# A change to a kernel

A Trainium2 kernel in raw Bass. Each change is traced through the code before it is run; then its result is given, and at the end why.

## The inputs

From the reference program:

~~~python
D_MODEL = 1024
BATCH = 1
SEQ = 512
DEPTH = 2
ROPE_THETA = 500000.0
NORM_EPS = 1e-6
Q_BLOCK = 128
MLA_HEADS = 8
MLA_NOPE_DIM = 64
MLA_ROPE_DIM = 32
MLA_QK_DIM = MLA_NOPE_DIM + MLA_ROPE_DIM
MLA_V_DIM = 64
MLA_Q_RANK = 384
MLA_KV_RANK = 256
CONV_CH = 512
CONV_WIDTH = 31
NSA_HEADS = 8
NSA_KV_GROUPS = 2
NSA_HEAD_DIM = 64
NSA_ROPE_DIM = NSA_HEAD_DIM // 4
NSA_N_BRANCH = 3
CMP_BLOCK = 32
CMP_STRIDE = 16
CMP_HIDDEN = 128
SLC_BLOCK = 64
SLC_TOP_N = 16
WINDOW = 512
NSA_Q_BLOCK = 64
FORCED_BLOCK_SCORE = 1e6
N_MIXERS = 3
D_FF = 4 * D_MODEL
IN_SPLITS = (
    MLA_Q_RANK,
    MLA_KV_RANK,
    MLA_ROPE_DIM,
    2 * CONV_CH,
    NSA_HEADS * NSA_HEAD_DIM,
    2 * NSA_N_BRANCH * NSA_KV_GROUPS * NSA_HEAD_DIM,
    NSA_N_BRANCH * NSA_HEADS,
    N_MIXERS * D_MODEL,
)
D_IN = sum(IN_SPLITS)
SPLIT_IDX = tuple(int(v) for v in np.cumsum(IN_SPLITS)[:-1])
CHUNK = 64
HEAD_DIM = 64
H_SPARSE = 8
H_FOX = 8
H_IDX = 8
D_IDX = 64
TOPK_MAX = 256
D_FF_2 = 2816
def setup_inputs(seed=0):
    out = dict(first_inputs(seed))
    for name, value in second_inputs(seed + 1).items():
        if name != "x":
            out[name + "_2"] = value
    return out
def setup_inputs(seed=0):
    import zlib
    import numpy as np
    out = dict(_drawn_inputs(seed))
    spreads = {}
    factors = {'g_mix': 6.67,
     'g_cq': 8.0,
     'g_ckv': 8.0,
     'g_q_mla': 8.0,
     'g_k_mla': 8.0,
     'b_glu': 8.0,
     'b_dw': 8.0,
     'g_conv_ln': 7.523,
     'b_conv_ln': 8.0,
     'b_conv_out': 8.0,
     'pe_cmp_k': 8.0,
     'pe_cmp_v': 4.383,
     'g_q_nsa': 8.0,
     'g_k_nsa': 8.0,
     'g_ffn': 3.004,
     'mod_b_2': 3.553,
     'norm1_g_2': 5.742,
     'norm2_g_2': 4.446,
     'conv_b_2': 8.0,
     'final_g_2': 2.706}
    for name, (base, spread) in spreads.items():
        noise = np.random.default_rng([zlib.crc32(name.encode()), seed]).standard_normal(out[name].shape)
        drawn = base * np.exp(spread * noise) if base else spread * noise
        out[name] = jnp.asarray(drawn.astype(out[name].dtype))
    for name, factor in factors.items():
        out[name] = (out[name] * factor).astype(out[name].dtype)
    return out
~~~

## The kernel

This version passes the check below. Parts that the changes do not touch are left out, as marked.

~~~python
from contextlib import ExitStack, contextmanager, nullcontext
import numpy as np
import concourse.bass as bass
from concourse import mybir
F32 = mybir.dt.float32
F32R = mybir.dt.float32r
BF16 = mybir.dt.bfloat16
I32 = mybir.dt.int32
ALU = mybir.AluOpType
ACT = mybir.ActivationFunctionType
AX = mybir.AxisListType.X
P = 128
T = 512
# ... lines 14 to 16 left out
DEPTH = 2
EPS = 1e-6
NEG = -1e30
NH, DH = 8, 64
MQK, MNOPE, MROPE = 96, 64, 32
QRANK, KVRANK = 384, 256
CONV_CH, TAPS = 512, 31
# ... lines 24 to 31 left out
C1 = {}
# ... lines 33 to 35 left out
    C1[name] = n
# ... lines 37 to 49 left out
    at, off = {}, 0
    for name, w in spec:
        at[name] = off
# ... lines 53 to 70 left out
NARENA = n
# ... lines 72 to 76 left out
def clear_all(pool, sems):
    numbers = sorted(s.num for s in sems)
    first = numbers[0]
    for n, after in zip(numbers, numbers[1:] + [None]):
        if after != n + 1:
            pool.sem_clear(range(first, n + 1))
            first = after
@contextmanager
def stage(m, names):
    ctx = ExitStack()
    m.parity = 1 - m.parity
    sems = [ctx.enter_context(m.nc.semaphore(f"{s}_{m.parity}")) for s in names.split()]
    with m.nc.Block() as block:
        if m.used:
            @block.gpsimd
            def _(pool):
                clear_all(pool, m.used[1])
        yield block, sems
    if m.used:
        m.used[0].close()
    m.used = (ctx, sems)
# ... lines 98 to 123 left out
def load_ahead(sp, m, c, done, j):
    sp.wait_ge(done, j)
    sp.dma_start(slab(m, c), m.wstream[chunk_flat(m, c) + RING]).then_inc(m.landed[c % RING], 16)
def load_ahead_loop(sp, m, base, done, iters, body, beside=None):
    with loop(sp, iters) as i:
        for j in range(body):
            if beside:
                beside(i, j)
            sp.wait_ge(done, i * body + j + 1)
            sp.dma_start(slab(m, base + j), m.wstream[m.layer * m.per_layer + i * body + (m.stream_base + base + j + RING)])\
                .then_inc(m.landed[(base + j) % RING], 16)
def weights_hi(act, m, base, i, j, body, chunk_done, hi_ready, at=None):
    at = j if at is None else at
# ... lines 137 to 143 left out
def high_ahead(act, m, base, count, chunk_done=None, split=None):
# ... lines 145 to 155 left out
def weights_lo(pool, m, base, i, j, body, hi_ready, lo_ready, at=None):
# ... lines 157 to 174 left out
def split_source_hi(act, m, source, make, made, src_hi):
    for k in range(KD):
        if make:
            act.wait_ge(made, k + 1)
        if make and make[1]:
            m.nc.scalar.activation(m.a_hi[:, k, :], source(k), ACT.Identity, bias=make[1](k)).then_inc(src_hi, 1)
        else:
            split_hi(m, k, source(k)).then_inc(src_hi, 1)
def split_source_lo(dve, m, source, make, made, src_hi, src_lo):
# ... lines 184 to 186 left out
    for k in range(KD):
# ... lines 188 to 191 left out
        else:
            split_lo(m, k, source(k)).then_inc(src_lo, 1)
# ... lines 194 to 198 left out
def split_pass(pe, m, base, i, j, body, bank, hi_ready, lo_ready, p, fresh=None):
# ... lines 200 to 232 left out
def split_products(pe, m, base, i, j, body, bank, hi_ready, lo_ready, fresh=None):
# ... lines 234 to 256 left out
class Beside:
    NAMES = "fill_done fill_hi fill_lo fill_out"
    def __init__(self, m, base, outs, bank, sems):
        self.m, self.base, self.outs, self.count = m, base, outs, len(outs)
        self.banks = [m.ps[:, b, :] for b in ((bank,) if isinstance(bank, int) else bank)]
        self.done, self.hi_ready, self.lo_ready, self.out = sems
    def bank(self, j):
        return self.banks[j % len(self.banks)]
    def begin(self, pe):
        pe.sem_inc(self.done, 1)
# ... lines 267 to 272 left out
    def low(self, pool, n):
        j, half = divmod(n, 2)
        if j < self.count:
            part = slice(half * (CHUNK // 2), (half + 1) * (CHUNK // 2))
            pool.wait_ge(self.hi_ready, j + 1)
            self.m.nc.gpsimd.tensor_tensor(self.m.w_lo[:, j % 2, part], slab(self.m, self.base + j)[:, part],
                                           self.m.w_hi[:, j % 2, part].bitcast(F32), ALU.subtract).then_inc(self.lo_ready, 1)
    def product(self, pe, n):
        j, p = divmod(n, 3)
        if j < self.count:
# ... lines 283 to 293 left out
            if p == 2:
                mm.then_inc(self.done, 1)
    def ahead(self, act):
        high_ahead(act, self.m, self.base, self.count, self.done)
    def copy_out(self, act, j):
# ... lines 299 to 321 stand in the diff
    for n in range(begin, end):
        c, k = divmod(n, TAPS + 1)
        total, source, out = m.ps[:, (7, 3)[k % 2], :], m.conv_in[:, c, k:k + T], m.conv[:, c, :]
        back = 1 if k == TAPS else 2
        if n >= back:
            dve.wait_ge(tapped, n - back + 1)
        if k == TAPS:
            nc.vector.tensor_tensor(out, out, m.ps[:, 3, :], ALU.add).then_inc(tapped, 1)
        elif k == 0:
            nc.vector.tensor_scalar(total, source, w[:, c, 0:1], m.param("b_dw", 4)[:, c:c + 1], ALU.mult, ALU.add).then_inc(tapped, 1)
        elif k == 1:
            nc.vector.tensor_scalar(total, source, w[:, c, 1:2], None, ALU.mult).then_inc(tapped, 1)
# ... lines 334 to 340 stand in the diff
    with stage(m, "chunk_done hi_ready lo_ready made src_hi src_lo act_evac dve_evac " + extra) as (block, (
            chunk_done, hi_ready, lo_ready, made, src_hi, src_lo, act_evac, dve_evac, *side)):
        counters = {"act": act_evac, "dve": dve_evac}
        if squares:
            squared, added = side[0:2]
# ... lines 346 to 348 left out
        def _(sp):
            load_ahead_loop(sp, m, base, lo_ready, iters, body,
                            beside=sync_side and (lambda i, j: sync_side(sp, i, j, *side)))
# ... lines 352 to 418 left out
def down_stage(m, base, blocks, update, run=None):
# ... lines 420 to 426 left out
    with stage(m, "chunk_done hi_ready lo_ready src_hi src_lo mod_added updated squared added finished") as (block, (
# ... lines 428 to 454 left out
        def products(pe, i, h, first, last):
# ... lines 456 to 501 left out
        def _(act):
            def cut(i, h):
# ... lines 504 to 526 left out
        def _(dve):
            def cut(i, h):
# ... lines 529 to 565 left out
def refined_rsqrt(m, dve, step, done, v, root, out, tmp):
    nc = m.nc
    nc.vector.reciprocal(out, root).then_inc(step, 1)
    dve.wait_ge(step, done + 1)
    nc.vector.tensor_tensor(tmp, v, out, ALU.mult).then_inc(step, 1)
    dve.wait_ge(step, done + 2)
    nc.vector.tensor_tensor(tmp, tmp, out, ALU.mult).then_inc(step, 1)
    dve.wait_ge(step, done + 3)
    nc.vector.tensor_scalar(tmp, tmp, -0.5, 1.5, ALU.mult, ALU.add).then_inc(step, 1)
    dve.wait_ge(step, done + 4)
# ... lines 576 to 655 left out
def in_turn(pool, cut, made):
    made.then_inc(cut[0], 1)
    cut[1] += 1
    pool.wait_ge(cut[0], cut[1])
def stacked_query(m, pool, out, source, half, cut):
    rows, other = slice(half, half + 64), slice(64 - half, 128 - half)
    in_turn(pool, cut, m.nc.gpsimd.tensor_copy(m.r(out)[rows, :], source[rows, :]))
    in_turn(pool, cut, m.nc.gpsimd.tensor_tensor(m.r(out)[other, :], source[rows, :], m.r(out)[rows, :].bitcast(F32), ALU.subtract))
def stacked_keys(m, pool, high, low, source, half, cut):
    rows = source[half:half + 64, :]
    for n in (half, 64 - half):
# ... lines 667 to 679 stand in the diff
        @block.sync
        def _(sp):
            for u in range(NU):
                if u % 3 == 1:
                    fill.load(sp, u // 3)
        def rows(j):
            return slice(64 * (j % 2), 64 * (j % 2) + 64)
        def other(j):
            return slice(64 - 64 * (j % 2), 128 - 64 * (j % 2))
        @block.tensor
# ... lines 690 to 695 stand in the diff
                    for qt, c in parts:
                        w = P * (qt + 1)
                        o = m.ps[:, bank, c:c + w]
                        products = terms(j, b)
                        for n_, (q, k) in enumerate(products):
                            mm = nc.tensor.matmul(o, q[:, qt * P:(qt + 1) * P], k[:, 0:w], start=(n_ == 0), stop=(n_ == len(products) - 1))
                    mm.then_inc(scores, 1)
            def turn(u):
                pe.wait_ge(exped, 3 * u + 3)
                for g, (bank, parts) in enumerate(PT_BANKS):
                    if u:
                        pe.wait_ge(lo_out, 3 * u - 2 + g)
                    for kt, c in parts:
                        for qt in range(kt, TT):
# ... lines 710 to 712 left out
            def product(u):
                j, b = divmod(u, nb)
                if u:
                    pe.wait_ge(o_out, u)
# ... lines 717 to 722 left out
                mm.then_inc(pv_done, 1)
# ... lines 724 to 741 left out
        def _(dve):
            def rowmax(u):
                for g, (bank, parts) in enumerate(SCORE_BANKS):
                    dve.wait_ge(scores, 3 * u + g + 1)
# ... lines 746 to 749 left out
                    r.then_inc(maxed, 1)
            def lows(u):
                for g, (bank, parts) in enumerate(PT_BANKS):
                    at, w = PT_SPAN[bank]
                    dve.wait_ge(hi_out, 3 * u + g + 1)
                    nc.vector.tensor_tensor(m.r(low)[:, at:at + w], m.ps[:, bank, 0:w], m.r(pt)[:, at:at + w].bitcast(F32), ALU.subtract)\
                        .then_inc(lo_out, 1)
            def finish(u):
                j, b = divmod(u, nb)
                dve.wait_ge(side_out, u + 1)
                nc.vector.tensor_tensor(out(b, j // 2)[rows(j), :], m.ps[rows(j), 6, :], side[rows(j), :], ALU.add).then_inc(o_out, 1)
            dve.wait_ge(masked, 2)
            rowmax(0)
# ... lines 763 to 775 stand in the diff
            def exps(u):
                if u >= 2:
                    act.wait_ge(transposed, 3 * (u - 1))
                total = 4 * column(*divmod(u, nb))
                for g, (bank, parts) in enumerate(SCORE_BANKS):
                    act.wait_ge(maxed, 3 * u + g + 1)
                    for qt, c in parts:
                        s = 4 * (u % 2) + qt
                        a = nc.scalar.activation(prob[:, u % 2, PROB_AT[qt]:PROB_AT[qt] + P * (qt + 1)], m.ps[:, bank, c:c + P * (qt + 1)],
                                                 ACT.Exp, bias=mx[:, s:s + 1], scale=-1.0, accum_out=totals[:, total + qt:total + qt + 1])
                    a.then_inc(exped, 1)
            def finish(u):
                j = u // nb
                act.wait_ge(pv_done, u + 1)
                nc.scalar.activation(side[rows(j), :], m.ps[other(j), 6, :], ACT.Copy).then_inc(side_out, 1)
# ... lines 791 to 797 left out
            for u in range(NU):
# ... lines 799 to 804 left out
                for g, (bank, parts) in enumerate(PT_BANKS):
                    at, w = PT_SPAN[bank]
                    act.wait_ge(transposed, 3 * u + g + 1)
                    if u:
                        act.wait_ge(pv_done, u)
                    nc.scalar.activation(m.r(pt)[:, at:at + w], m.ps[:, bank, 0:w], ACT.Copy).then_inc(hi_out, 1)
                chunks_out(u)
            chunks_out(NU)
            finish(NU - 1)
            fill.ahead(act)
        @block.gpsimd
# ... lines 816 to 823 stand in the diff
    with stage(m, "chunk_done hi_ready lo_ready src_hi src_lo gated added unparked mod_added mod_summed mod_biased first_done") as (
            block, (chunk_done, hi_ready, lo_ready, src_hi, src_lo, gated, added, unparked, mod_added, mod_summed, mod_biased, first_done)):
        later = REST_MERGE if modulate else ()
        @block.sync
# ... lines 828 to 892 left out
        def _(act):
            def cut(b):
# ... lines 895 to 908 left out
        def _(dve):
            adds = 0
            def cut(b):
# ... lines 912 to 914 left out
            def gate(b, j):
# ... lines 916 to 974 left out
def head_norm_stage(m, gates):
# ... lines 976 to 982 left out
    LOW, ROWS = 64, 64 + COLS
    row, picks, pairs, key_picks = (m.r(a)[0:ROWS, :] for a in m.spreading)
# ... lines 985 to 992 left out
    tiles += [(m.raw[:, 5 + n, :], ("pair", n), None) for n in range(6)] + [(m.kcmp[0:64, :], ("query", 28), None)]
    with stage(m, "picked cleared sums_out filled varied rooted step inverted sized turned cut_hi cut_lo spread normed "
                  + Beside.NAMES) as (block, (
            picked, cleared, sums_out, filled, varied, rooted, step, inverted, sized, turned, cut_hi, cut_lo, spread, normed, *side)):
        fill = Beside(m, C1["gate"], gates, 5, side)
# ... lines 998 to 1006 left out
        def _(act):
# ... lines 1008 to 1014 left out
            for part, at in halves:
                count = part.stop - part.start
                nc.scalar.activation(picks[part, :], m.ident[part, at:at + COLS], ACT.Copy).then_inc(picked, 1)
                heads = key_picks[part].rearrange("k (h d) -> k h d", d=MQK)
# ... lines 1019 to 1034 left out
        def _(dve):
            nc.vector.memset(var[:, :, 28:29], 1.0).then_inc(filled, 1)
            nc.vector.memset(row[32:LOW, :].bitcast(F32), 0.0).then_inc(cleared, 1)
# ... lines 1038 to 1056 left out
            nc.vector.tensor_tensor(row_lo, m.ps[0:COLS, 6, :], row_hi.bitcast(F32), ALU.subtract).then_inc(cut_lo, 1)
            for n, (view, _, gain) in enumerate(tiles):
# ... lines 1059 to 1063 left out
                else:
                    nc.vector.tensor_tensor(view, view, m.ps[0:r, n % 5, 0:c], ALU.mult).then_inc(normed, 1)
# ... lines 1066 to 1097 left out
def token_major(m, out, t, slot, kt, width, weight, first=True, last=True):
    terms = split_terms(m, slot)
# ... lines 1100 to 1109 left out
def first_front_stage(m, source, make):
    nc = m.nc
    base = C1["front"]
    BANK, HID, ROWS, V, SUM = (0, 1, 2), (4, 5), 4, (1, 2, 4, 5), 6
    split = [c for c in FIRST_FRONT if c[0] not in ("w1", "w2")]
    at = [FIRST_FRONT.index(c) for c in split]
# ... lines 1116 to 1127 left out
    with stage(m, "chunk_done hi_ready lo_ready made src_hi src_lo slab_done parked sig_done halved keys_shifted values_shifted cleared "
# ... lines 1129 to 1166 left out
        def _(pe):
# ... lines 1168 to 1230 left out
            def values(k):
# ... lines 1232 to 1327 left out
        def _(act):
# ... lines 1329 to 1338 left out
            for n, (kind, k) in enumerate(split):
# ... lines 1340 to 1370 left out
                if (kind, k) == ("conv", 7):
                    act.wait_ge(slab_done, 5)
                    nc.scalar.activation(m.kcmp_sq[0:64, :], m.ps[0:64, 4, 128:190], ACT.Square)
                    nc.scalar.activation(m.kcmp[0:64, :], m.ps[0:64, 4, 128:190], ACT.Copy, scale=m.param("gk_nsa", 1)[0:64]).then_inc(kcmp_out, 1)
# ... lines 1375 to 1381 left out
            for u, (kind, k) in enumerate(units):
# ... lines 1383 to 1396 left out
                if kind == "rope":
                    nc.scalar.activation(m.q_rope[:, k, :], unit_bank(u), ACT.Copy, scale=m.param("gq_rope", 1)).then_inc(q_out, 1)
# ... lines 1399 to 1403 left out
        def _(dve):
# ... lines 1405 to 1458 left out
            taps = 0
            for n, (kind, k) in enumerate(split):
# ... lines 1461 to 1474 left out
                elif kind == "latent":
                    dve.wait_ge(lat_hi, k + 1)
                    nc.vector.scalar_tensor_tensor(m.r(m.latent_lo[k]), bank(n), gains[k], m.r(m.latent_hi[k]).bitcast(F32),
                                                   ALU.mult, ALU.subtract).then_inc(lat_lo, 1)
                    if k in (1, 2, 4):
                        first = 3 if k == 4 else 0
                        if k == 2:
                            dve.wait_ge(lat_added, 1)
                        nc.vector.tensor_tensor(m.squares[first], m.squares[first], m.squares[k], ALU.add).then_inc(lat_added, 1)
# ... lines 1484 to 1515 left out
            for t in range(TT):
                dve.wait_ge(v_out, t + 1)
                nc.vector.tensor_tensor(m.r(m.v_nsa)[:, t, :, DH:P], by_head(m.ps[:, V[t], 0:256]),
                                        m.r(m.v_nsa)[:, t, :, 0:DH].bitcast(F32), ALU.subtract).then_inc(v_low, 1)
# ... lines 1520 to 1526 left out
            for h in range(NH):
                dve.wait_ge(r_cos, h // 4 + 1)
                dve.wait_ge(r_sin, h // 4 + 1)
                rows = slice(32 * (h % 4), 32 * (h % 4) + 32)
                nc.vector.tensor_tensor(m.q_mla[MNOPE:MQK, h, :], m.q_rope[rows, h // 4, :], m.q_turn[rows, h // 4, :], ALU.add)
            for k in range(4):
                u = 6 + k
                dve.wait_ge(unit_squared, u + 1)
                for half in range(2):
                    c = nc.vector.tensor_copy(m.k_mla[0:MNOPE, 2 * k + half, :], unit_bank(u)[64 * half:64 * half + 64, :])
                c.then_inc(k_out, 1)
            front_taps(m, dve, tapped, taps, TAPS_FRONT)
            for t in range(TT):
# ... lines 1540 to 1552 stand in the diff
        ptc = m.p[:, 2 * T:4 * T].rearrange("p (s t) -> p s t", s=2)
        blocks = m.p[:, 4 * T:4 * T + 384]
        keys = blocks[:, 0:128].rearrange("p (g c) -> p g c", g=2)
        vals = blocks[:, 128:384].rearrange("p (g c) -> p g c", g=2)
        mask = m.con("mask_c", TT * J).rearrange("p (t o j) -> p t o j", t=TT, o=1).to_broadcast([P, TT, 4, J])
        rows = lambda ap: ap.rearrange("p (r j) -> p r j", j=J)
        heads = lambda ap: ap.rearrange("p (t h j) -> p t h j", t=TT, h=4)
# ... lines 1560 to 1565 left out
        def _(pool):
            cuts = 0
            def low(n):
                fill.low(pool, n)
# ... lines 1570 to 1593 stand in the diff
        @block.scalar
        def _(act):
            def key_high(n):
                half = 64 * (n % 2)
                for row in (half, 64 - half):
                    nc.scalar.activation(m.r(m.k_hi[:, n, :])[row:row + 64, :], m.raw[half:half + 64, 9 + n // 2, :], ACT.Copy).then_inc(k_high, 1)
            def query_high(j):
                own = slice(64 * (j % 2), 64 * (j % 2) + 64)
                nc.scalar.activation(m.r(m.q_cut[:, j, :])[own, :], m.raw[own, 5 + j // 2, :], ACT.Copy).then_inc(q_high, 1)
            act.wait_ge(cleared, 1)
            for half in range(2):
                nc.scalar.activation(keys[64 * half:64 * half + 64, :, J * half:J * half + NCMP],
                                     m.kcmp[0:64, :].rearrange("k (g j) -> k g j", g=2), ACT.Copy).then_inc(keys_placed, 1)
# ... lines 1607 to 1613 stand in the diff
            for g in range(2):
                act.wait_ge(centred, g + 1)
# ... lines 1616 to 1622 stand in the diff
                nc.scalar.activation(ptc[:, g, :], m.ps[:, 2 + g, :], ACT.Copy).then_inc(copied, 1)
                query_high(g)
            fill.copy_out(act, 1)
            fill.high(act, 3)
            for j in range(2, NH):
# ... lines 1628 to 1632 left out
        def _(pe):
            fill.begin(pe)
            keep_busy(m, 6, 1)
            pe.wait_ge(keys_placed, 2)
            for g in range(2):
# ... lines 1638 to 1642 left out
                mm.then_inc(scores, 1)
# ... lines 1644 to 1652 left out
            for pair in range(4):
                g, half = pair // 2, slice(64 * (pair % 2), 64 * (pair % 2) + 64)
                pe.wait_ge(copied, g + 1)
                if pair >= 2:
                    pe.wait_ge(o_out, pair - 1)
                nc.tensor.matmul(m.ps[:, 4 + pair % 2, :], vals[half, g, :], ptc[half, g, :], start=True, stop=True).then_inc(pv_done, 1)
# ... lines 1659 to 1663 left out
        def _(dve):
            nc.vector.memset(blocks, 0.0).then_inc(cleared, 1)
            for g in range(2):
                s, top = sc[:, g, :], st[:, 32 * g:32 * g + 16]
                dve.wait_ge(scores, g + 1)
                nc.vector.tensor_tensor(heads(s), heads(m.ps[:, g, :]), mask, ALU.add).then_inc(masked, 1)
                dve.wait_ge(masked, g + 1)
                nc.vector.tensor_reduce(top, rows(s), AX, ALU.max).then_inc(maxed, 1)
                dve.wait_ge(maxed, g + 1)
                nc.vector.tensor_tensor(rows(s), rows(s), each(top), ALU.subtract).then_inc(centred, 1)
            for g in range(2):
                s, a = sc[:, g, :], st[:, 32 * g:32 * g + 32]
                top, total = a[:, 0:16], a[:, 16:32]
                dve.wait_ge(exped, g + 1)
                nc.vector.tensor_reduce(total, rows(s), AX, ALU.add).then_inc(summed, 1)
                dve.wait_ge(summed, g + 1)
                nc.vector.reciprocal(top, total).then_inc(inverted, 1)
                dve.wait_ge(inverted, g + 1)
                by_token = lambda ap: ap.rearrange("p (t h) -> p t h", t=TT)
                nc.vector.tensor_tensor(by_token(total), by_token(top), by_token(m.gcmp)[:, :, 4 * g:4 * g + 4], ALU.mult).then_inc(weighted, 1)
# ... lines 1684 to 1690 stand in the diff
    NAMES = "cleared weighed packed turned rows_out picked spread_done normed"
    COLS, LOW = P, 64
    def __init__(self, m, totals, units, targets, sems):
        self.m, self.totals, self.units, self.targets, self.count = m, totals, units, targets, len(targets)
# ... lines 1695 to 1697 left out
    def pack(self, dve, gates=None):
        m, nc, U = self.m, self.m.nc, self.units
        nc.vector.memset(self.table, 0.0).then_inc(self.cleared, 1)
        part = self.totals[:, 0:TT * U]
        nc.vector.reciprocal(part, part).then_inc(self.weighed, 1)
        done = 1
        if gates is not None:
# ... lines 1705 to 1708 left out
            done = 3
        by_unit = part.rearrange("p (u t) -> p t u", t=TT)
        table = m.r(self.table).rearrange("p (t c) -> p t c", t=TT)
        dve.wait_ge(self.weighed, done)
# ... lines 1713 to 1715 left out
        nc.vector.tensor_tensor(table[:, :, self.LOW:self.LOW + U], by_unit, table[:, :, 0:U].bitcast(F32), ALU.subtract).then_inc(self.packed, 1)
# ... lines 1717 to 1721 left out
    def pick(self, act):
        heads = self.picks.rearrange("k (u d) -> k u d", d=DH)
        n = 2 * self.count
        for at in (0, self.LOW):
# ... lines 1726 to 1742 left out
def gate_stage(m, base, rest, logits, totals, units, targets, modulate=False, conv=False):
# ... lines 1744 to 1752 left out
    with stage(m, "chunk_done hi_ready lo_ready evaced mod_added totalled summed mean centred squared varied varsum rooted step rstd_done "
# ... lines 1754 to 1757 left out
        shares = Shares(m, totals, units, targets, share_sems)
# ... lines 1759 to 1765 left out
        def _(dve):
# ... lines 1767 to 1781 left out
            for c in range(CCH):
                nc.vector.tensor_tensor(x(c), x(c), mu, ALU.subtract).then_inc(centred, 1)
# ... lines 1784 to 1805 left out
            for c in range(CCH):
                nc.vector.scalar_tensor_tensor(x(c), x(c), m.param("g_ln", 4)[:, c:c + 1], rstd, ALU.mult, ALU.mult).then_inc(scaled, 1)
# ... lines 1808 to 1813 left out
        def _(pool):
            for c in range(count):
                weights_lo(pool, m, base, 0, c, count, hi_ready, lo_ready)
                if conv and 5 <= c < 9:
                    pair = c - 5
                    o = m.o_nsa[:, pair, :]
                    for b in range(2):
                        pool.wait_ge(shares.normed, 2 * pair + b + 1)
                        if b:
                            pool.wait_ge(merged, 2 * pair + 1)
                        nc.gpsimd.tensor_tensor(o, o, targets[2 * pair + b], ALU.add).then_inc(merged, 1)
# ... lines 1825 to 1849 left out
        def _(act):
            weights_hi(act, m, base, 0, 0, count, chunk_done, hi_ready)
            for c in range(count):
# ... lines 1853 to 1871 left out
                if conv and c == 8:
                    for k in range(CCH):
                        act.wait_ge(scaled, k + 1)
                        nc.scalar.activation(sq[:, k, :], x(k), ACT.Sigmoid, bias=m.param("b_ln", 4)[:, k:k + 1]).then_inc(sig_done, 1)
# ... lines 1876 to 1956 left out
def first_layer(m, par):
    nc = m.nc
    X = lambda k: m.x[:, k, :]
    raw = lambda n: m.raw[:, n, :]
    scratch = lambda k: m.p[:, k * T:(k + 1) * T]
    g_mix, g_ffn = (lambda k, g=g: m.param(g, 1 + k)[:, k:k + 1] for g in ("g_mix", "g_ffn"))
    norm_stage(m, X, KD, D, params=par, squared_before=m.layer > 0)
    first_front_stage(m, scratch, normed_tiles(m, scratch, g_mix))
    tile = lambda at: m.tiles_at(at)
    gates = [tile(at) for at in (0, 1, 2, 3, 4, 11, 12, 17, 61, 62, 34, 35, 36, 37, 18, 19, 20, 21, 22, 23, 24, 25, 13, 14)]
# ... lines 1967 to 1978 stand in the diff
                                 (lambda k: m.o_nsa[:, k, :], lambda n: gates[16 + n], None),
                                 (lambda k: m.conv[:, k, :], lambda n: gates[8 + n],
                                  lambda n: m.param("b_out", 8)[:, n:n + 1])], parked=True)
    add_x = lambda eng, bank, n, _=None: nc.vector.tensor_tensor(m.x[:, n, :], m.x[:, n, :], bank, ALU.add)
    if m.layer < DEPTH - 1:
        linear_stage(m, C1["wout"], 1, 8, [("dve", add_x)] * 8, source=scratch, extra="squared added", squares=True)
    else:
        positions = Positions(m)
        linear_stage(m, C1["wout"], 1, 8, [("dve", add_x)] * 8, source=scratch, extra="squared added " + Positions.NAMES, squares=True,
# ... lines 1988 to 1990 left out
    squared_up_stage(m, C1["ff_up"], 8, g_ffn)
    down_stage(m, C1["ff_down"], FF1 // P // 2, lambda n, bank: add_x(None, bank, n), 0 if m.layer == DEPTH - 1 else None)
class Positions:
    NAMES = "pos_loaded step args lut"
    def __init__(self, m):
        self.m, self.done = m, 0
        self.ang, self.low, self.r, self.rc = (m.hidden[:, k, :] for k in range(4))
# ... lines 1998 to 2002 left out
    def steps(self, dve, n, pos_loaded, step, args, lut):
        m, nc = self.m, self.m.nc
        ang, low, r, rc = self.ang, self.low, self.r, self.rc
# ... lines 2006 to 2011 left out
        def then(ins):
            ins.then_inc(step, 1)
            self.done += 1
            dve.wait_ge(step, self.done)
# ... lines 2016 to 2040 left out
def column(w, f):
    return w[:, f:f + 1] if isinstance(f, int) else w[:, bass.ds(f, 1)]
def add_modulation(m, dve, acc, weights, k, c, mod_added):
    dve.wait_ge(mod_added, c + 1)
    m.nc.vector.scalar_tensor_tensor(acc, weights, column(m.con("cvec", KD), k), acc, ALU.mult, ALU.add).then_inc(mod_added, 1)
# ... lines 2046 to 2058 left out
REST_GATE, REST_MERGE, REST_WOUT, REST_UP = (range(KD * n, KD * (n + 1)) for n in range(4))
def rest_chunk(n):
    return n % KD, (0, 2, 1, 3)[n // KD]
def load_modulation(m, sp, n, first, mod_added):
    if n - REST_SLOTS >= first:
        sp.wait_ge(mod_added, n - REST_SLOTS - first + 1)
    sp.dma_start(m.rest_slots[:, n % REST_SLOTS, :], m.modw[m.layer * REST + n]).then_inc(m.mod_landed[n % REST_SLOTS], 16)
def rest_modulation(m, dve, n, first, mod_added):
# ... lines 2067 to 2071 left out
    else:
        dve.wait_ge(mod_added, n - first)
# ... lines 2074 to 2093 left out
def front_stage(m, source, make, gates):
    nc = m.nc
    base, count = C2["front"], 22 + len(gates)
# ... lines 2097 to 2099 left out
    neg, absx, low, ex = (m.small[:, 192:224], m.small[:, 224:256], m.small[:, 0:32], m.small[:, 32:64])
    work = m.work
    order = [(h, qt) for h in range(NH) for qt in range(1, TT)]
    BANKS, SCORES, ROWS, CUM = (0, 1, 2), (3, 4, 7), 5, 6
# ... lines 2104 to 2112 left out
    with stage(m, "chunk_done hi_ready lo_ready made src_hi src_lo evaced cos_done shuffled sin_done tile_turned keys_out rows_turned "
# ... lines 2114 to 2119 left out
        def _(sp):
# ... lines 2121 to 2131 left out
            sp.wait_ge(rows_set, 16 * 4 * NH)
        @block.gpsimd
        def _(pool):
            heads = [cut, 0]
            for c in range(count):
# ... lines 2137 to 2143 left out
                if c == 3:
                    pool.wait_ge(keys_out, 2)
                    for half in (64, 0):
                        nc.gpsimd.tensor_tensor(m.r(key_lo)[half:half + 64, :], m.raw[64:128, 8, :], m.r(key_hi)[64:128, :].bitcast(F32),
                                                ALU.subtract).then_inc(key_low, 1)
                        pool.wait_ge(key_low, 2 - half // 64)
                if c - 1 in q_cut_at:
                    pair = q_cut_at[c - 1]
                    pool.wait_ge(q_high, 2 * pair + 2)
                    for h in (2 * pair, 2 * pair + 1):
                        rows_, other = slice(64 * (h % 2), 64 * (h % 2) + 64), slice(64 - 64 * (h % 2), 128 - 64 * (h % 2))
                        nc.gpsimd.tensor_tensor(m.r(index_cut[:, h, :])[other, :], m.raw[rows_, 4 + pair, :],
                                                m.r(index_cut[:, h, :])[rows_, :].bitcast(F32), ALU.subtract).then_inc(q_low, 1)
# ... lines 2157 to 2316 left out
def gated_up_stage(m, source, make):
    nc = m.nc
    base = C2["ff_up"]
# ... lines 2320 to 2325 left out
    with stage(m, "chunk_done hi_ready lo_ready made src_hi src_lo zeroed copied tap1 tap2 tap3 sig_done half_done pair_done "
# ... lines 2327 to 2390 left out
        def _(dve):
# ... lines 2392 to 2429 left out
            with dve.Fori(1, MOD_END) as i:
# ... lines 2431 to 2433 left out
                nc.vector.scalar_tensor_tensor(acc_mod, m.up_slot, column(c_mod, i), acc_mod, ALU.mult, ALU.add).then_inc(mod_added, 1)
# ... lines 2435 to 2439 left out
def second_layer(m, par):
# ... lines 2441 to 2444 left out
    raw = lambda n: m.raw[:, n, :]
# ... lines 2446 to 2451 left out
    gates = [m.tiles_at(at) for at in (9, 61, 8, 6, 7, 2, 3, 62, 10, 11, 12, 13, 14, 15, 16, 17)]
    at = FRONT_GATES
    front_stage(m, scratch, normed_tiles(m, scratch, gain(0), mod(0)), gates[0:at])
    def terms(j, b):
# ... lines 2456 to 2472 left out
    first = REST_WOUT[0]
# ... lines 2474 to 2480 left out
    m.param = lambda name, w: view("par", PAR2[name], w)
# ... lines 2482 to 2486 left out
    m.totals = view("small", 192, 64)
    m.raw = tiles("work", 0, 10)
    m.qf, m.kf = tiles("work", 10 * T, 8), tiles("work", 18 * T, 8)
    m.q_cut, m.k_hi, m.k_lo = tiles("work", 26 * T, 8), tiles("work", 4 * T, 1), tiles("work", 5 * T, 1)
# ... lines 2491 to 2502 left out
def build(nc, wstream, modw_first, modw, par1, par2, con, causal, tri, vecs, pos, xT, outT, upto=None):
    with ExitStack() as ctx:
# ... lines 2505 to 2520 left out
        def view(name, off, w):
            return arena[:, AR[name] + off:AR[name] + off + w]
        def work(at, w=T):
# ... lines 2524 to 2535 left out
        def as_split(a):
            row, column = divmod(a.offset, NARENA)
# ... lines 2538 to 2562 left out
        m.q_cut, m.k_hi, m.k_lo = tiles("work", 18 * T, 8), tiles("work", 26 * T, 4), tiles("work", 30 * T, 4)
# ... lines 2564 to 2567 left out
        m.cvec_from_1 = view("con", CON["cvec"] - 1, KD + 1)
        m.ident_bf = view("idb", 0, 64).bitcast(BF16)
        m.causal_bf = view("caub", 0, 64).bitcast(BF16)
        m.small = view("small", 0, 256)
# ... lines 2572 to 2574 left out
        m.param = lambda name, w: view("par", PAR1[name], w)
        m.raw = tiles("work", 0, 13)
        m.v_nsa = work(13, 4 * T).rearrange("p (t g d) -> p t g d", t=TT, d=P)
        m.krope = work(17)
        m.q_mla, m.k_mla = tiles("work", 18 * T, 8), tiles("work", 26 * T, 8)
        m.v_mla = work(34, 8 * T).rearrange("p (t h d) -> p t h d", t=TT, d=P)
# ... lines 2581 to 2587 stand in the diff
        m.o_branch = tiles("work", 5 * T, 4), tiles("work", 38 * T, 4)
        m.totals = view("extra", 440, 96)
        m.share_table, m.share_rows, m.share_picks = work(55), work(56), work(57, 3 * T)
        m.gn, m.gcmp = view("small", 64, 96), view("small", 160, 32)
        m.hid, m.hsig = tiles("extra", 0, 2, 62), tiles("extra", 124, 2, 62)
        m.kcmp, m.vcmp = view("extra", 248, 62), tiles("extra", 310, 2, 64)
        with nc.Block() as block:
            @block.sync
            def _(sp):
# ... lines 2597 to 2599 left out
                sp.dma_start(view("con", 0, NCON - 2 * KD), con[:, 0:NCON - 2 * KD]).then_inc(loaded, 16)
                sp.dma_start(m.con("final_g", 2 * KD), vecs).then_inc(loaded, 16)
                sp.dma_start(m.pt[:, T:T + P], causal).then_inc(loaded, 16)
# ... lines 2603 to 2621 left out
def constants():
# ... lines 2623 to 2632 left out
    def table(rot, pos):
        half = rot // 2
# ... lines 2635 to 2670 left out
def col_tiles(w, n0, count, kt=KD):
# ... lines 2672 to 2690 left out
        put_chunks(stream, place["conv", 2 * c], col_tiles(w, u2 + CONV_CH + c * P, 1))
        put_chunks(stream, place["conv", 2 * c + 1], col_tiles(w, u2 + c * P, 1))
# ... lines 2693 to 2720 left out
        for half in range(2):
            stream[place["w1", 2 * n_ + half]] = a[half]
        stream[place["w2", n_], :, 0:64] = i[name + "2"][l]
    put_chunks(stream, at + C1["gate"], col_tiles(w, gm, 24))
# ... lines 2725 to 2757 left out
    qa, ka, va, qi, ki, wi, qf, kf, vf, ff, gates = np.cumsum([0, 512, 64, 64, 512, 64, 8, 512, 512, 512, 8])
# ... lines 2759 to 2770 left out
    put_chunks(stream, at + C2["gate"], col_tiles(w, gates, 16))
# ... lines 2772 to 2793 left out
def host_arrays(i):
# ... lines 2795 to 2799 left out
    first = [modulation_chunks(i["mod_w_2"][l], 0, 2) for l in range(DEPTH)]
# ... lines 2801 to 2805 left out
def kernel(**inputs):
# ... lines 2807 to 2811 left out
    args = [nc.dram_tensor(n_, a.shape, mybir.dt.from_np(a.dtype), kind="ExternalInput").ap() for n_, a in arrays.items()]
# ... lines 2813 to 2816 left out
~~~

## The check

Each version is built for the chip and then run in the instruction-level simulator with its race detector on. The run must end, and the outputs must be finite and agree with the reference within bounds. A version can fail by a data race, a semaphore race, a deadlock, NaN or inf, wrong values, a read of memory that it has not written, or a refusal by the build. The simulator fills memory that was never written with NaN and refuses most reads of bytes that still belong to an earlier tile.

## Change 1, to the kernel above

~~~diff
--- before.py
+++ after.py
@@ -299,23 +299,25 @@
         if j < self.count:
             act.wait_ge(self.done, j + 2)
             self.m.nc.scalar.activation(self.outs[j], self.bank(j), ACT.Copy).then_inc(self.out, 1)
-def conv_taps(m, dve, tapped, first, begin, end):
+def pool_taps(m, pool, multiplied, tapped, first, begin, end):
     nc = m.nc
     w = m.param("w_dw", CCH * TAPS).rearrange("p (c w) -> p c w", c=CCH)
     for n in range(begin, end):
         c, k = divmod(n, TAPS + 1)
         out, source = (m.conv[:, c, :], m.conv_other)[k % 2], m.conv_in[:, c, k:k + T]
-        back = 1 if k == TAPS else 2
-        if n - back >= first:
-            dve.wait_ge(tapped, n - back - first + 1)
+        products = sum(1 < q % (TAPS + 1) < TAPS for q in range(first, n + 1))
+        if n > first:
+            pool.wait_ge(tapped, n - first)
         if k == TAPS:
-            nc.vector.tensor_tensor(m.conv[:, c, :], m.conv[:, c, :], m.conv_other, ALU.add).then_inc(tapped, 1)
+            nc.gpsimd.tensor_tensor(m.conv[:, c, :], m.conv[:, c, :], m.conv_other, ALU.add).then_inc(tapped, 1)
         elif k == 0:
-            nc.vector.tensor_scalar(out, source, w[:, c, 0:1], m.param("b_dw", 4)[:, c:c + 1], ALU.mult, ALU.add).then_inc(tapped, 1)
+            nc.gpsimd.tensor_scalar(out, source, w[:, c, 0:1], m.param("b_dw", 4)[:, c:c + 1], ALU.mult, ALU.add).then_inc(tapped, 1)
         elif k == 1:
-            nc.vector.tensor_scalar(out, source, w[:, c, 1:2], None, ALU.mult).then_inc(tapped, 1)
+            nc.gpsimd.tensor_scalar(out, source, w[:, c, 1:2], 1.0, ALU.mult, ALU.mult).then_inc(tapped, 1)
         else:
-            nc.vector.scalar_tensor_tensor(out, source, w[:, c, k:k + 1], out, ALU.mult, ALU.add).then_inc(tapped, 1)
+            nc.gpsimd.tensor_scalar(m.tap_product, source, w[:, c, k:k + 1], 1.0, ALU.mult, ALU.mult).then_inc(multiplied, 1)
+            pool.wait_ge(multiplied, products)
+            nc.gpsimd.tensor_tensor(out, out, m.tap_product, ALU.add).then_inc(tapped, 1)
 def front_taps(m, dve, tapped, begin, end):
     nc = m.nc
     w = m.param("w_dw", CCH * TAPS).rearrange("p (c w) -> p c w", c=CCH)
@@ -334,7 +336,7 @@
         else:
             nc.vector.scalar_tensor_tensor(out if k == TAPS - 1 else total, source, w[:, c, k:k + 1], total, ALU.mult, ALU.add)\
                 .then_inc(tapped, 1)
-TAPS_FRONT, TAPS_ATT = 96, 112
+TAPS_FRONT, TAPS_ATT, TAPS_LATE = 96, 112, 16
 def linear_stage(m, base, iters, body, evac, source=None, make=None, post=None, extra="", sync_side=None, squares=False, beside=None, tail=None,
                  beside_act=None):
     assert body % RING == 0
@@ -667,13 +669,13 @@
         in_turn(pool, cut, m.nc.gpsimd.tensor_copy(m.r(high)[n:n + 64, :], rows))
     for n in (half, 64 - half):
         in_turn(pool, cut, m.nc.gpsimd.tensor_tensor(m.r(low)[n:n + 64, :], rows, m.r(high)[half:half + 64, :].bitcast(F32), ALU.subtract))
-def attention_stage(m, nb, terms, values, masks, causal, out, totals, column, gates=(), base=0, taps=None, heads=NH):
+def attention_stage(m, nb, terms, values, masks, causal, out, totals, column, gates=(), base=0, taps=None, late=None, heads=NH):
     nc = m.nc
     NU = heads * nb
     prob, pt, low, side = m.prob, m.pt_hi, m.pt_lo, m.o_side
     mx = m.small[:, 0:8]
-    with stage(m, "masked scores maxed exped transposed hi_out lo_out pv_done side_out o_out tapped " + Beside.NAMES) as (block, (
-            masked, scores, maxed, exped, transposed, hi_out, lo_out, pv_done, side_out, o_out, tapped, *side_sems)):
+    with stage(m, "masked scores maxed exped transposed hi_out lo_out pv_done side_out o_out multiplied tapped cut " + Beside.NAMES) as (block, (
+            masked, scores, maxed, exped, transposed, hi_out, lo_out, pv_done, side_out, o_out, multiplied, tapped, cut, *side_sems)):
         fill = Beside(m, base, gates, 7, side_sems)
         inner = 3 * len(gates) - 2
         unit_of = [-1] + [n * NU // inner for n in range(inner)] + [NU]
@@ -690,6 +692,8 @@
         def _(pe):
             def score(u):
                 j, b = divmod(u, nb)
+                if late and u == late[0]:
+                    pe.wait_ge(cut, late[1])
                 for g, (bank, parts) in enumerate(SCORE_BANKS):
                     if u:
                         pe.wait_ge(exped, 3 * (u - 1) + g + 1)
@@ -763,13 +767,9 @@
             for u in range(NU):
                 if u + 1 < NU:
                     rowmax(u + 1)
-                    if taps:
-                        conv_taps(m, dve, tapped, taps, taps + 2 * u, taps + 2 * u + 1)
                 if u:
                     finish(u - 1)
                 lows(u)
-                if taps:
-                    conv_taps(m, dve, tapped, taps, taps + 2 * u + (u + 1 < NU), taps + 2 * u + 2)
             finish(NU - 1)
         @block.scalar
         def _(act):
@@ -816,8 +816,15 @@
         def _(pool):
             nc.gpsimd.memset(causal[:, 0:T - P], 0.0).then_inc(masked, 1)
             nc.gpsimd.tensor_copy(causal[:, T - P:T], m.causal_bf).then_inc(masked, 1)
+            done = 0
             for n in range(2 * len(gates)):
                 fill.low(pool, n)
+                if n == 1 and late:
+                    late[2](pool, cut)
+                if taps and n >= 2:
+                    upto = TAPS_LATE * (n - 1) // (2 * len(gates) - 2)
+                    pool_taps(m, pool, multiplied, tapped, taps, taps + done, taps + upto)
+                    done = upto
 def merge_stage(m, base, branches, parked=False, modulate=False):
     nc = m.nc
     NB = len(branches)
@@ -1540,13 +1547,35 @@
                 dve.wait_ge(values_out, t + 1)
                 nc.vector.scalar_tensor_tensor(m.r(m.v_mla)[:, t, :, DH:P], by_head(unit_bank(10 + t)), lat_rstd[:, TT + t:TT + t + 1],
                                                m.r(m.v_mla)[:, t, :, 0:DH].bitcast(F32), ALU.mult, ALU.subtract)
+def low_keys(m, pool, n, cut, cuts):
+    half = 64 * (n % 2)
+    for row in (half, 64 - half):
+        m.nc.gpsimd.tensor_tensor(m.r(m.k_lo[:, n, :])[row:row + 64, :], m.raw[half:half + 64, 9 + n // 2, :],
+                                  m.r(m.k_hi[:, n, :])[half:half + 64, :].bitcast(F32), ALU.subtract).then_inc(cut, 1)
+        cuts += 1
+        pool.wait_ge(cut, cuts)
+    return cuts
+def low_query(m, pool, j, cut, cuts):
+    own, other = slice(64 * (j % 2), 64 * (j % 2) + 64), slice(64 - 64 * (j % 2), 128 - 64 * (j % 2))
+    m.nc.gpsimd.tensor_tensor(m.r(m.q_cut[:, j, :])[other, :], m.raw[own, 5 + j // 2, :],
+                              m.r(m.q_cut[:, j, :])[own, :].bitcast(F32), ALU.subtract).then_inc(cut, 1)
+    pool.wait_ge(cut, cuts + 1)
+    return cuts + 1
+def late_cuts(m):
+    def cuts_of_second_group(pool, cut):
+        cuts = 0
+        for n in (1, 3):
+            cuts = low_keys(m, pool, n, cut, cuts)
+        for j in range(NH // 2, NH):
+            cuts = low_query(m, pool, j, cut, cuts)
+    return cuts_of_second_group
 def compressed_attention_stage(m, gates, base):
     nc = m.nc
     J = NCMP + 1
     with stage(m, "cleared keys_placed values_placed scores masked maxed centred exped summed inverted weighted scaled transposed copied "
-                  "pv_done o_out q_high k_high cut tapped " + Beside.NAMES) as (block, (
+                  "pv_done o_out q_high k_high cut " + Beside.NAMES) as (block, (
             cleared, keys_placed, values_placed, scores, masked, maxed, centred, exped, summed, inverted, weighted, scaled, transposed, copied,
-            pv_done, o_out, q_high, k_high, cut, tapped, *side)):
+            pv_done, o_out, q_high, k_high, cut, *side)):
         fill = Beside(m, base, gates, (7, 6), side)
         sc = m.p[:, 0:2 * T].rearrange("p (s w) -> p s w", s=2)
         st = m.small[:, 0:64]
@@ -1570,24 +1599,14 @@
                 pool.wait_ge(fill.lo_ready, n + 1)
             low(0)
             low(1)
-            for n in range(4):
-                b, half = n // 2, 64 * (n % 2)
-                pool.wait_ge(k_high, 2 * n + 2)
-                for row in (half, 64 - half):
-                    nc.gpsimd.tensor_tensor(m.r(m.k_lo[:, n, :])[row:row + 64, :], m.raw[half:half + 64, 9 + b, :],
-                                            m.r(m.k_hi[:, n, :])[half:half + 64, :].bitcast(F32), ALU.subtract).then_inc(cut, 1)
-                    cuts += 1
-                    pool.wait_ge(cut, cuts)
-                if n % 2:
-                    low(n + 1)
-                    low(n + 2)
-            for j in range(NH):
-                own, other = slice(64 * (j % 2), 64 * (j % 2) + 64), slice(64 - 64 * (j % 2), 128 - 64 * (j % 2))
+            for n in (0, 2):
+                pool.wait_ge(k_high, n + 2)
+                cuts = low_keys(m, pool, n, cut, cuts)
+                low(n + 2)
+                low(n + 3)
+            for j in range(NH // 2):
                 pool.wait_ge(q_high, j + 1)
-                nc.gpsimd.tensor_tensor(m.r(m.q_cut[:, j, :])[other, :], m.raw[own, 5 + j // 2, :],
-                                        m.r(m.q_cut[:, j, :])[own, :].bitcast(F32), ALU.subtract).then_inc(cut, 1)
-                cuts += 1
-                pool.wait_ge(cut, cuts)
+                cuts = low_query(m, pool, j, cut, cuts)
                 if j == 2:
                     low(6)
                     low(7)
@@ -1607,7 +1626,7 @@
             fill.high(act, 0)
             fill.high(act, 1)
             key_high(0)
-            key_high(1)
+            key_high(2)
             for n in range(4):
                 nc.scalar.activation(vals[J * n:J * n + NCMP, :, DH * (n % 2):DH * (n % 2) + DH], m.vcmp[0:NCMP, :, :], ACT.Copy)\
                     .then_inc(values_placed, 1)
@@ -1616,7 +1635,7 @@
                 nc.scalar.activation(sc[:, g, :], sc[:, g, :], ACT.Exp).then_inc(exped, 1)
             fill.copy_out(act, 0)
             fill.high(act, 2)
-            key_high(2)
+            key_high(1)
             key_high(3)
             for g in range(2):
                 act.wait_ge(transposed, g + 1)
@@ -1684,7 +1703,6 @@
                 dve.wait_ge(weighted, g + 1)
                 nc.vector.tensor_tensor(rows(s), rows(s), each(total), ALU.mult).then_inc(scaled, 1)
             for pair in range(4):
-                conv_taps(m, dve, tapped, TAPS_ATT, TAPS_ATT + 4 * pair, TAPS_ATT + 4 * pair + 4)
                 dve.wait_ge(pv_done, pair + 1)
                 nc.vector.tensor_copy(m.o_nsa[:, pair, :], m.ps[:, 4 + pair % 2, :]).then_inc(o_out, 1)
 class Shares:
@@ -1967,12 +1985,13 @@
     head_norm_stage(m, gates[0:3])
     after = lambda tile: lambda j, qt: tile[:, T - P * (qt + 1):T]
     attention_stage(m, 1, lambda j, b: ((m.q_mla[0:MQK, j, :], m.k_mla[0:MQK, j, :]),), lambda j, b, kt: m.r(m.v_mla)[:, kt, j, :],
-                    after(tile(61)), tile(61), lambda b, pair: m.o_mla[:, pair, :], m.totals, lambda j, b: 2 * NH + j, gates=gates[3:5], base=C1["gate"] + 3,
+                    after(m.causal_wide), m.causal_wide, lambda b, pair: m.o_mla[:, pair, :], m.totals, lambda j, b: 2 * NH + j, gates=gates[3:5], base=C1["gate"] + 3,
                     taps=TAPS_FRONT)
     compressed_attention_stage(m, gates[5:9], C1["gate"] + 5)
     attention_stage(m, 2, lambda j, b: [(m.r(m.q_cut)[:, j, :], m.r(k)[:, 2 * b + j // 4, :]) for k in (m.k_hi, m.k_lo)],
-                    lambda j, b, kt: m.r(m.v_nsa)[:, kt, 2 * b + j // 4, :], after(tile(9)), tile(9),
-                    lambda b, pair: m.o_branch[b][:, pair, :], m.totals, lambda j, b: 4 * (j // 2) + 2 * b + j % 2, gates=gates[9:14], base=C1["gate"] + 9)
+                    lambda j, b, kt: m.r(m.v_nsa)[:, kt, 2 * b + j // 4, :], after(m.causal_wide), m.causal_wide,
+                    lambda b, pair: m.o_branch[b][:, pair, :], m.totals, lambda j, b: 4 * (j // 2) + 2 * b + j % 2, gates=gates[9:14], base=C1["gate"] + 9,
+                    taps=TAPS_ATT, late=(NH, 8, late_cuts(m)))
     targets = [m.o_branch[b][:, pair, :] for pair in range(4) for b in range(2)] + [m.o_mla[:, pair, :] for pair in range(4)]
     gate_stage(m, C1["gate"] + 14, gates[14:], gates[0:14], m.totals, 3 * NH, targets, conv=True)
     merge_stage(m, C1["merge"], [(lambda k: m.o_mla[:, k, :], lambda n: gates[n], None),
@@ -2581,7 +2600,8 @@
         m.tiles_at = lambda at: work(at)
         PADDED = 544
         m.conv, m.conv_in = tiles("x", 0, CCH, PADDED)[:, :, 0:T], tiles("x", PADDED, CCH, PADDED)
-        m.conv_other = view("x", 5 * PADDED, T)
+        m.conv_other, m.tap_product = view("x", 5 * PADDED, T), view("x", 5 * PADDED + T, T)
+        m.causal_wide = view("x", 5 * PADDED + 2 * T, T // 2).bitcast(BF16)
         m.conv_scratch = work(26, 8 * T)
         m.o = tiles("work", 42 * T, 8)
         m.o_mla, m.o_nsa = tiles("work", 42 * T, 4), tiles("work", 46 * T, 4)
~~~

### Trace

1. The hunks in order.
- `conv_taps` (VectorE) becomes `pool_taps` (GpSimd): new `m.tap_product`, new semaphore `multiplied`, wait on `tapped`.
- New constant `TAPS_LATE = 16`.
- `attention_stage` gains `late` and the semaphores `multiplied`, `cut`.
- `score(u)` waits `cut >= late[1]` at `u == late[0]`.
- The VectorE taps leave the attention loop.
- The attention pool block runs `late[2]` at `n == 1` and `pool_taps` from `n == 2`.
- New `low_keys`, `low_query`, `late_cuts`; `tapped` leaves the compressed stage.
- The compressed pool block cuts keys 0, 2 and queries 0 to 3 only.
- ScalarE order becomes `key_high` 0, 2, 1, 3.
- The taps leave the compressed VectorE block.
- Both first-layer attentions use `m.causal_wide`; the second takes `taps=112`, `late=(8, 8, ...)`.
- Layout in "x": `tap_product`, `causal_wide`.

2. Tap coverage. There are 4 × 32 = 128 steps; the front does 0 to 95. First attention: `gates[3:5]`, n = 0..3, divisor 2. n = 2 gives upto 8, n = 3 gives 16, so steps 96 to 111. Second attention: `gates[9:14]`, n = 0..9, divisor 8, upto = 2(n − 1) = 2, 4, ..., 16, so steps 112 to 127. All are c = 3; k runs 0..15, then 16..31. Every step is issued once.

3. Counts in `pool_taps`, first = 96. n = 96 (k = 0) writes `m.conv[:, 3, :]`, `tapped` = 1. n = 97 waits `tapped >= 1`, writes `conv_other`, `tapped` = 2. n = 98: `products` counts q with 1 < q % 32 < 31 in 96..98, which is 1; it waits `tapped >= 2`, multiplies, waits `multiplied >= 1`, adds. n = 111: `products` = 14, `tapped >= 15`. With first = 112: n = 112 has no `tapped` wait and relies on the stage boundary, `products` = 1; n = 126 (k = 30) gives 15; n = 127 waits `tapped >= 15` and adds `conv_other`. The Trainium skill, "GPSIMD Engine Reference", warns that consecutive Pool instructions are no barrier between the cores. Is `tap_product` overwritten under the previous add? `pool.wait_ge(tapped, n - first)` demands that add's completion. The add's read is held by `pool.wait_ge(multiplied, products)`. Even k sums into `conv`, odd k into `conv_other`, as before; `source * w * 1.0` equals the old product. All operands are in SBUF; the PSUM accumulators belong to `front_taps`, still on VectorE.

4. Layout of "x" in fp32 words, PADDED = 544. `conv_other` 2720..3232, `tap_product` 3232..3744, `causal_wide` 3744..4000. `conv_in[:, 3]` spans 2176..2720, and k + T reaches at most 542. The size of "x" is left out; `m.x[:, n, :]` for 8 tiles of 512 needs 4096, and 4000 fits. The code that parks and restores x is left out. `conv_other` is written at n = 97 before n = 99 reads it; `tap_product` is written in the same step before its read.

5. The `causal_wide` dtype. 256 words bitcast to bf16 are 512 elements, so `causal[:, 0:T - P]` and `causal[:, T - P:T]` cover it exactly. Byte offset 3744 × 4 is aligned. The pool writes both parts at the start of each attention stage and VectorE waits `masked >= 2`. `after` slices `T - P * (qt + 1):T`, width P(qt + 1), as before. `m.causal_bf` is already bf16, so the copy keeps its values. The reading line in `rowmax` is left out. In the second attention the old mask was `tile(9)`, which is `m.raw[:, 9]`, the source of `low_keys` for n = 1. The memset now goes to "x", so it no longer destroys that source.

6. Compressed stage, keys. ScalarE raises `k_high` by 2 per call: 0 → 2, key 2 → 4, key 1 → 6, key 3 → 8. The pool waits `n + 2`: 2 for n = 0, 4 for n = 2. Both match the new order. Can `k_high >= 4` be met by other increments? The Trainium skill, "PSUM — Partial Sum Buffer", states that the ScalarE queue is strict FIFO, and the counts stay of the form used for calls 1 and 2 in issue order. `low` calls: 0, 1, then 2, 3, 4, 5, then 6, 7 at j = 2; all eight remain. Circular wait? `key_high(2)` now precedes `fill.copy_out(act, 0)` and has no wait. `low(2)` needs `hi_ready >= 2`, from `fill.high(act, 1)`; `low(4)` needs `fill.high(act, 2)`, which depends on chunk 0 and lows 0, 1, issued earlier. `low(6)` needs `fill.high(act, 3)`, after `copy_out(act, 1)`, needing lows 2, 3. No cycle forms. `q_high` waits j + 1 for j = 0..3 are unchanged. Values 6, 8 of `k_high` and 5..8 of `q_high` go unwaited; the block end precedes their use, and the clear comes one stage later.

7. Late cuts, counts. `low_keys` for n = 1, 3 gives 2 + 2, `low_query` for j = 4..7 gives 4: `cut` ends at 8 = `late[1]`. Each increment is followed by `pool.wait_ge(cut, cuts)`, so 8 means all landed. With nb = 2, u = 8 is j = 4, b = 0. For u < 8, j ≤ 3 and the key index `2 * b + j // 4` is 0 or 2; for u ≥ 8 it is 1 or 3. `k_lo[1]`, `k_lo[3]`, `q_cut[4..7]` are first read at `score(8)`, behind the wait. The pool reaches the cuts after `fill.low` 0 and 1, which need only `hi_ready >= 1`; where chunk 0's high part is made is left out, and `fill.ahead(act)` ends a stage for that purpose.

8. Does the second attention overwrite the sources of the late cuts? `m.o_branch[0] = tiles("work", 5 * T, 4)` is `m.raw[:, 5..8]`. `low_query` reads `m.raw[own, 5 + j // 2]`: tile 7 for j = 4, 5 and tile 8 for j = 6, 7. VectorE `finish(u)` writes `out(b, j // 2)`. For u < 8 the pair is 0 or 1, tiles 5, 6 (b = 0) and 38, 39 (b = 1), not read by the late cuts. Tile 7 is first written at `finish(8)`, which waits `side_out >= 9`; that follows `pv_done >= 9`, from `product(8)`, which TensorE issues after `score(8)` and its `cut >= 8` wait. The chain orders the write behind the reads. `low_keys` reads tiles 9, 10; `gates[9:14]` are tiles 62, 34, 35, 36, 37, and `k_hi`, `k_lo`, `q_cut` lie at 26..33 and 18..25. Disjoint. In the compressed stage `gates[5:9]` are 11, 12, 17, 61, also clear of 7 to 10.

9. Removed blocks. The deleted `conv_taps` calls carried only `tapped` waits, which spaced VectorE's own taps. `rowmax`, `finish`, `lows` and the `o_nsa` copy keep their own waits on `scores`, `side_out`, `hi_out`, `pv_done`. The removed compressed cuts took the waits on `k_high` 6, 8 and `q_high` 5..8, replaced by the stage boundary. `fill.low` in attention touches `w_lo`, `w_hi` and slabs, none shared with taps or cuts; taps wait only on the pool's own increments, so they delay later lows and cannot block them. `m.conv` is finished before `gate_stage` reads it. Second-layer calls pass neither `taps` nor `late`; two more semaphores are merely allocated.

10. Weighing. Counts, coverage, layout and orderings agree with the printed lines, and no fault was followed to a failure. The riskiest new access is the late read of `m.raw[:, 7]` and `m.raw[:, 8]` against the `o_branch[0]` writes, closed by `pe.wait_ge(cut, late[1])`. Next is the reuse of `tap_product`, closed by `pool.wait_ge(tapped, n - first)`. What remains open lies in unprinted code: the bf16 mask in `rowmax`, and use of "x" above word 3232. The forecast is a pass.

Verdict before the run: it passes the check (chance of passing: 77 in 100).

### Result

The version failed with a data race.

~~~text
RaceCondition: Serialization hazard (Pool instruction with Q7 core 4 reading SBUF partitions 64-79 then Pool instruction with Q7 core 0 reading SBUF partitions 64-79): the earlier instruction is Pool instruction #110 and engine Pool is only synchronized with Pool instructions through #106 when the current instruction issues; two Q7 cores both reading, or both writing, the same 16 SBUF partitions at the same time can corrupt data and hang the Pool engine (seen on trn2 hardware). Make the Pool engine wait for the earlier instruction's completion before it issues the current one.
Earlier instruction:
I-4645 :  PL TensorTensor wait:S[fill_hi_0]>=1 out=[dt.float32r@weights_lo_set+512:[[2048, 128], [1, 512]]] in=[dt.float32@arena_set+1536:[[44587, 128], [1, 512]], dt.float32@weights_hi_set+512:[[2048, 128], [1, 512]]] op=AluOpType.subtract  update:S[fill_lo_0]++1
Current instruction:
I-4646 :  PL TensorTensor out=[dt.float32r@split26_52_set+264704:[[4096, 64], [1, 512]]] in=[dt.float32@arena_set+2866368:[[44587, 64], [1, 512]], dt.float32@split26_52_set+262656:[[4096, 64], [1, 512]]] op=AluOpType.subtract  update:S[cut_0]++1
~~~

## Trying a fix

The message pairs two Pool instructions in the second attention. #110 is `fill.low(pool, 1)`: it starts at partition 0, so core 4 reads partitions 64-79, and it raises `fill_lo_0`. The current one is the first subtract of `low_keys` for n = 1, with `half` = 64: its operands start at 64, so core 0 reads partitions 64-79. The line `late[2](pool, cut)` set this off; between it and `fill.low` stands no wait for completion. In the compressed stage each `low` is followed by `pool.wait_ge(fill.lo_ready, n + 1)`. The repair must supply that wait, for a count of 2, before the late cuts. Waiting after every `fill.low` would do too, but the other calls and the taps all start at partition 0.

~~~diff
--- before.py
+++ after.py
@@ -821,4 +821,5 @@
                 fill.low(pool, n)
                 if n == 1 and late:
+                    pool.wait_ge(fill.lo_ready, 2)
                     late[2](pool, cut)
                 if taps and n >= 2:
~~~

Calls 0 and 1 raise `fill.lo_ready` to 2, so the wait holds the first cut until every core has finished #110 and, each core working in order, the mask writes before it. Both calls need only `hi_ready` of 1, so no new cycle forms; later increments follow the wait in Pool order. The last cut is already waited for before the next low. The remaining risk is a fault in left-out lines, such as the use of "x" above word 3232. A pass is likely. Chance of passing: 85 in 100.

The patched version passed the check.

The pass confirms that the low products had to complete before the first late cut. The wait for `fill.lo_ready` of 2 cures the fault and gives up only the overlap of that cut with the two low products and the mask writes before it; the change stays whole. The patched version was not run on a chip. The printed lines show no other place to mend: the second-layer calls pass no `late`, and the remaining lows and taps all start at partition 0.

## Why change 1 failed

The rule comes from the message: two Q7 cores must not both read, or both write, the same 16 partitions at once, even at different bytes. Cores are counted from an operand's start partition, so one that starts at 64 clashes with one over all 128. Before the change these cuts stood in the compressed stage, where the local `low(n)` ends in a wait on `fill.lo_ready`. The message reports corruption and hangs seen on trn2.

The trace in hindsight. Step 7 passed the spot: "The pool reaches the cuts after `fill.low` 0 and 1, which need only `hi_ready >= 1`". It tested for deadlock but did not ask whether those lows have completed when the first cut issues. Step 9 then closed it with "`fill.low` in attention touches `w_lo`, `w_hi` and slabs, none shared with taps or cuts", as if disjoint bytes sufficed.

The printed code showed the sign: the compressed stage's `low(n)` carries `pool.wait_ge(fill.lo_ready, n + 1)` although its cuts share no bytes with the lows, and the attention block calls bare `fill.low`. Step 3 cited the no-barrier warning but applied it only within `pool_taps`. Step 10 wrote that what remains open "lies in unprinted code"; the missing wait belonged in printed lines, which the patched version mends with one line. The counts in steps 2 to 8 recount correctly.

To carry over. When a GpSimd instruction is moved behind other GpSimd work whose operands start at a different partition, check whether different cores would read, or write, the same 16 partitions in the two. If so, a wait on the earlier instruction's completion or an explicit drain must stand between them, even where the bytes are disjoint; a sub-range whose partitions fall to the same cores in both does not need it for this rule. Compare the waits that surrounded it at the old site, including those inside local wrappers.
